# A change to a kernel

A Trainium2 kernel in Tile. Each change is traced through the code before it is run; then its result is given, and at the end why.

## The inputs

From the reference program:

~~~python
D_MODEL = 1024
BATCH = 1
SEQ = 512
DEPTH = 2
CTX_LEN = 256
GRID_W = 64
SGU_HEADS = 4
SGU_HEAD_DIM = 64
SGU_W = SGU_HEADS * SGU_HEAD_DIM
CHUNK = 128
FNET_GROUPS = 4
FNET_GROUP_DIM = 64
FNET_W = FNET_GROUPS * FNET_GROUP_DIM
MLA_HEADS = 4
QK_NOPE_DIM = 128
QK_ROPE_DIM = 64
QK_DIM = QK_NOPE_DIM + QK_ROPE_DIM
V_DIM = 128
Q_LORA = 256
KV_LORA = 128
MLA_W = MLA_HEADS * V_DIM
Q_BLOCK = 128
ROPE_THETA = 10000.0
OFF_U = 0
OFF_V = OFF_U + SGU_W
OFF_F = OFF_V + SGU_W
OFF_Q = OFF_F + FNET_W
OFF_KV = OFF_Q + Q_LORA
OFF_KR = OFF_KV + KV_LORA
IN_W = OFF_KR + QK_ROPE_DIM
MIX_W = SGU_W + FNET_W + MLA_W
N_EXPERTS = 16
EC_FACTOR = 2
D_EXPERT = 512
EPS = 1e-6
kernel_name = "hybrid_dit_sgu_fnet_mla_ecmoe"
_drawn_inputs = setup_inputs
def setup_inputs(seed: int = 0) -> dict:
    key = jax.random.key(seed)
    ks = jax.random.split(key, 22)
    def nrm(k, shape, scale):
        return jax.random.normal(k, shape, jnp.float32) * scale
    return {
        "x": nrm(ks[0], (BATCH, SEQ, D_MODEL), 1.0),
        "c": nrm(ks[1], (BATCH, D_MODEL), 1.0),
        "ctx": nrm(ks[2], (BATCH, CTX_LEN, D_MODEL), 1.0),
        "c_ctx": nrm(ks[3], (D_MODEL,), 1.0),
        "w_ada": nrm(ks[4], (DEPTH, D_MODEL, 6 * D_MODEL), 0.5 * D_MODEL ** -0.5),
        "b_ada": nrm(ks[5], (DEPTH, 6 * D_MODEL), 0.01),
        "w_in": nrm(ks[6], (DEPTH, D_MODEL, IN_W), D_MODEL ** -0.5),
        "sgu_norm": 1.0 + nrm(ks[7], (DEPTH, SGU_W), 0.01),
        "w_sgu": nrm(ks[8], (DEPTH, SGU_HEADS, CHUNK, CHUNK), CHUNK ** -0.5),
        "b_sgu": 1.0 + nrm(ks[9], (DEPTH, SGU_HEADS, CHUNK), 0.01),
        "q_lora_norm": 1.0 + nrm(ks[10], (DEPTH, Q_LORA), 0.01),
        "w_uq": nrm(ks[11], (DEPTH, Q_LORA, MLA_HEADS * QK_DIM), Q_LORA ** -0.5),
        "kv_lora_norm": 1.0 + nrm(ks[12], (DEPTH, KV_LORA), 0.01),
        "w_ukv": nrm(ks[13], (DEPTH, KV_LORA, MLA_HEADS * (QK_NOPE_DIM + V_DIM)), KV_LORA ** -0.5),
        "q_norm": 1.0 + nrm(ks[14], (DEPTH, QK_DIM), 0.01),
        "k_norm": 1.0 + nrm(ks[15], (DEPTH, QK_DIM), 0.01),
        "w_out": nrm(ks[16], (DEPTH, MIX_W, D_MODEL), MIX_W ** -0.5),
        "w_router": nrm(ks[17], (DEPTH, D_MODEL, N_EXPERTS), D_MODEL ** -0.5),
        "w_gate": nrm(ks[18], (DEPTH, N_EXPERTS, D_MODEL, D_EXPERT), D_MODEL ** -0.5),
        "w_up": nrm(ks[19], (DEPTH, N_EXPERTS, D_MODEL, D_EXPERT), D_MODEL ** -0.5),
        "w_down": nrm(ks[20], (DEPTH, N_EXPERTS, D_EXPERT, D_MODEL), D_EXPERT ** -0.5),
    }
def setup_inputs(seed=0):
    import zlib
    import numpy as np
    out = dict(_drawn_inputs(seed))
    spreads = {}
    factors = {'ctx': 4.679,
     'b_ada': 4.495,
     'sgu_norm': 8.0,
     'b_sgu': 8.0,
     'q_lora_norm': 8.0,
     'kv_lora_norm': 8.0,
     'q_norm': 8.0,
     'k_norm': 8.0}
    for name, (base, spread) in spreads.items():
        noise = np.random.default_rng([zlib.crc32(name.encode()), seed]).standard_normal(out[name].shape)
        drawn = base * np.exp(spread * noise) if base else spread * noise
        out[name] = __import__('jax').numpy.asarray(drawn.astype(out[name].dtype))
    for name, factor in factors.items():
        out[name] = (out[name] * factor).astype(out[name].dtype)
    return out
~~~

## The kernel

This version passes the check below. Parts that the changes do not touch are left out, as marked.

~~~python
import math
from contextlib import ExitStack
import numpy as np
import concourse.bass as bass
import concourse.tile as tile
from concourse import mybir
from concourse.masks import make_identity
from concourse._compat import with_exitstack
F32 = mybir.dt.float32
F32R = mybir.dt.float32r
BF16 = mybir.dt.bfloat16
I32 = mybir.dt.int32
U32 = mybir.dt.uint32
AF = mybir.ActivationFunctionType
OP = mybir.AluOpType
AX = mybir.AxisListType
PSUM = bass.MemoryType.PSUM
DRAM = bass.MemoryType.DRAM
EPS = 1e-6
NM = 258
PGW = 8 * NM
NPG = 18
NAW = 2
DEPTH_W = 4
NT4 = 6
NT2 = 7
FG2 = (3, 7)
FH = 1
PG = lambda l, p, a: p
AW = lambda l, p, a: a
A1 = lambda l, p, a: a if l else p
RP = {"W2": PG, "W3": AW, "four": AW, "Wuq": AW, "Wo": PG}
OV1 = 4
RQ = (0, 8, 8, 9)
OV2 = 0
XW = 4
KVS = lambda m, p, r, s, t: (m, p, r, s, t)
FS = 2
FG3 = 1
FX = 0
FQ = 1
FK = 2
@with_exitstack
def tile_hybrid_dit(ctx: ExitStack, tc: tile.TileContext, I: dict, out: bass.AP, mark=lambda s: None):
    nc = tc.nc
    D = 1024
    LT, CT = 4, 2
    NE = 16
    act, dve, pool, pe = nc.scalar, nc.vector, nc.gpsimd, nc.tensor
    cst = ctx.enter_context(tc.tile_pool(name="cst", bufs=1))
    pgp = ctx.enter_context(tc.tile_pool(name="pgp", bufs=NPG))
    wk = ctx.enter_context(tc.tile_pool(name="wk", bufs=2))
    st = ctx.enter_context(tc.tile_pool(name="st", bufs=4))
    ps = ctx.enter_context(tc.tile_pool(name="ps", bufs=1, space=PSUM))
    dr = ctx.enter_context(tc.tile_pool(name="dr", bufs=1, space=DRAM))
    uid = [0]
    def nm(s):
        uid[0] += 1
        return f"{s}{uid[0]}"
    def page(dt=F32):
        return pgp.tile([128, PGW], dt, tag="pg", name=nm("pg"), bufs=NPG)
    def awp(dt=F32):
        return pgp.tile([128, PGW], dt, tag="aw", name=nm("aw"), bufs=NAW)
    def psA():
        return ps.tile([128, 1024], F32, tag="A", name=nm("A"), bufs=2)
    def psB():
        return ps.tile([128, 512], F32, tag="B", name=nm("B"), bufs=4)
    def t4(dt=F32):
        return wk.tile([128, 1024], dt, tag="t4", name=nm("t4"), bufs=NT4)
    def t2(dt=F32):
        return wk.tile([128, 512], dt, tag="t2", name=nm("t2"), bufs=NT2)
    def small(w, dt=F32):
        return st.tile([128, w], dt, tag=f"s{w}", name=nm("s"), bufs=4 if w == 16 else 6)
    def ld(o, i):
        return nc.sync.dma_start(o, i)
    def f(ap):
        return ap.bitcast(F32)
    def copy(o, i, **k):
        act.activation(o, i, AF.Copy, **k)
    def sub(eng, lo, full, hi):
        eng.tensor_tensor(lo, full, f(hi), op=OP.subtract)
    def split(src, hi, lo, eng=None):
        copy(hi, src)
        sub(eng or dve, lo, src, hi)
    lastmm = [None]
    def mm(o, a, b, first, last):
        lastmm[0] = pe.matmul(o, a, b, start=first, stop=last, skip_group_check=True)
        return lastmm[0]
    def mm3(o, a, b, first, last):
        mm(o, a[0], b[0], first, False)
        mm(o, a[0], b[1], False, False)
        mm(o, a[1], b[0], False, last)
    def rms(o, ss, n):
        pool.tensor_scalar(o, ss, 1.0 / n, EPS, op0=OP.mult, op1=OP.add)
        e = mhalf[:, :o.shape[-1]]
        if len(o.shape) == 3:
            e = mhalf[:, :1].unsqueeze(1).to_broadcast(list(o.shape))
        pool.tensor_tensor(o, o, e, op=OP.pow)
    def sumsq(acc, src):
        j = t2(BF16) if src.shape[-1] <= 512 else wk.tile([128, 1024], BF16, tag="t2", name=nm("t2"), bufs=NT2)
        act.activation(j[:, :src.shape[-1]], src, AF.Square, accum_out=acc)
    ident = cst.tile([128, 128], F32, name="ident")
    make_identity(nc, ident)
    mhalf = cst.tile([128, 8], F32, name="mhalf")
    pool.memset(mhalf, -0.5)
    iota = cst.tile([128, 512], F32, name="iota")
    pool.iota(iota, pattern=[[1, 512]], base=0, channel_multiplier=0, allow_small_or_imprecise_dtypes=True)
    hcol = cst.tile([64, 1], F32, name="hcol")
    pool.memset(hcol[0:32], 0.0)
    pool.memset(hcol[32:64], 1.0)
    sel = cst.tile([128, 16], F32, name="sel")
    dve.tensor_tensor(sel, ident[:, 0:16], ident[:, 32:48], op=OP.add)
    dve.tensor_tensor(sel, sel, ident[:, 64:80], op=OP.add)
    dve.tensor_tensor(sel, sel, ident[:, 96:112], op=OP.add)
    ccol = cst.tile([128, 2, 8], F32, name="ccol")
    ld(ccol[:, 0, :], I["c"].rearrange("o (p j) -> p (o j)", j=8))
    ld(ccol[:, 1, :], I["c_ctx"].rearrange("(p j) -> p j", j=8))
    cT = cst.tile([128, 8, 32], F32, tag="k1", name="cT", bufs=1)
    pool.memset(cT, 0.0)
    act.activation(cT[:, :, 0:2].rearrange("p j s -> p s j"), ccol, AF.Silu)
    cols = {}
    rows = {}
    mod1 = {}
    mod2 = {}
    adps = {}
    def ada_load(l, hf, u, w):
        v = I["w_ada"][l].rearrange("(p j) n -> p j n", j=8)[:, 2 * u:2 * u + 2]
        for c in range(2):
            ld(w[:, 0:2048].rearrange("p (j c n) -> p j c n", j=2, c=2)[:, :, c],
               v[:, :, c * 1024 + hf * 512:c * 1024 + (hf + 1) * 512])
        return w
    def ada_half(l, hf, u, w, dep=None):
        if u == 0:
            adps[l, 0, hf] = psB()
        p = adps[l, 0, hf]
        for j in range(2):
            for q in range(4):
                x = mm(p[32 * q:32 * q + 32, 0:256], cT[:, 2 * u + j, :],
                       w[:, j * 1024 + q * 256:j * 1024 + (q + 1) * 256], u + j == 0, u + j == 4)
                if dep and j + q == 0:
                    after(x, dep)
        if u < 3:
            return
        if hf == 0:
            mod1[l] = cst.tile([128, 2, 48], F32, tag="mod1", name=f"mod1_{l}", bufs=2)
            mod2[l] = cst.tile([128, 2, 16], F32, tag="mod2", name=f"mod2_{l}", bufs=2)
        m = mod1[l]
        a = t2()
        copy(a[:, 0:256], p[:, 0:256])
        t = psB()
        for x in range(2):
            pe.transpose(t[:, x * 128:(x + 1) * 128], a[:, x * 128:(x + 1) * 128], ident)
        tv = t[:, 0:256].rearrange("p (b c r w) -> p b c r w", b=2, c=2, r=2)
        def part(v, c):
            return v.rearrange("p (c h r b) -> p c h b r", c=2, h=2, r=2)[:, c, hf]
        for s in range(2):
            for c in range(2):
                dve.tensor_tensor(part(m[:, s, 0:16], c), tv[:, :, c, :, s], part(cols[l][:, 7:23], c), op=OP.add)
        dve.tensor_scalar(m[:, :, 8 + 4 * hf:12 + 4 * hf], m[:, :, 8 + 4 * hf:12 + 4 * hf], 1.0, None, op0=OP.add)
    def ada_unit(l, g, j):
        if j == 0:
            adps[l, g] = psB()
        p = adps[l, g]
        w = awp()
        ld(w[:, 0:2048], I["w_ada"][l].rearrange("(p j) n -> p j n", j=8)[:, j, g * 2048:(g + 1) * 2048])
        for q in range(4):
            mm(p[32 * q:32 * q + 32, :], cT[:, j, :], w[:, q * 512:(q + 1) * 512], j == 0, j == 7)
        if j == 7:
            ada_finish(l, g)
# ... lines 170 to 203 left out
    def gate_b(g, l, which, s):
        for h in range(2):
            p = psB()
            for k in range(4):
                c = 16 + 8 * (which - 1) + 4 * h + k
                pe.transpose(p[:, k * 128:(k + 1) * 128], mod1[l][:, s, c:c + 1].to_broadcast([128, 128]), ident)
            if h:
                dve.tensor_copy(g[:, 512:1024], p)
            else:
                copy(g[:, 0:512], p)
    def gate_half(g, l, s):
        p = psB()
        for q in range(4):
            for k in range(4):
                c = 24 + 4 * (q % 2) + k
                mm(p[32 * q:32 * q + 32, k * 128:(k + 1) * 128], mod1[l][:, s, c:c + 1].to_broadcast([128, 32]),
                   ident, True, True)
        copy(g, p)
        return g
    def after(a, b):
        tc.add_manual_dep(a.ins, b.ins.name, mybir.DependencyInfo(mybir.DependencyClass.Sync,
                                                                  mybir.DependencyReason.DATA), reason="order")
    inflight = []
    def wload(o, i):
        d = ld(o, i)
        if len(inflight) >= DEPTH_W:
            after(d, inflight[-DEPTH_W])
        inflight.append(d)
    queue = []
    def fill(n):
        for _ in range(min(n, len(queue))):
            mark("+ada")
            queue.pop(0)()
            mark("-ada")
# ... lines 238 to 240 left out
    xc_d = dr.tile([256, 1024], F32, name="xc_d")
    xr_d = [dr.tile([512, 1024], F32, name="xr_d"), dr.tile([256, 1024], F32, name="xrc_d")]
    def load_cols(l):
        c = cst.tile([128, 71], F32, tag="colp", name=f"colp{l}", bufs=2)
        ld(c, I["colp"][l])
        cols[l] = c
    def load_rows(l, r, kn):
        def src(o, n):
            return bass.AP(tensor=I["rowp"].tensor, offset=I["rowp"].offset + l * 640 + o, ap=[[0, 128], [1, n]])
        ld(r, src(0, 512))
        ld(kn, src(512, 128))
        rows[l] = r
    def load_w(src, c0, n, scale=None, later=None, rp=page):
        K = src.shape[0] // 128
        kk = max(1, 2048 // n)
        W = []
        v = src.rearrange("(k p) n -> p k n", p=128)
        for i, k0 in enumerate(range(0, K, kk)):
            m = min(kk, K - k0)
            raw, hi, lo = rp(), page(F32R), page(F32R)
            rv = raw[:, 0:m * n].rearrange("p (k n) -> p k n", k=m)
            hm = m if later is None else m // 2
            for j in range(0, m, hm):
                ld(rv[:, j:j + hm], v[:, k0 + j:k0 + j + hm, c0:c0 + n])
            def fin(i=i, k0=k0, m=m, hi=hi, lo=lo, raw=raw, rv=rv):
                if scale is not None:
                    for j in range(m):
                        dve.tensor_scalar(rv[:, j], rv[:, j], scale[:, k0 + j:k0 + j + 1], None, op0=OP.mult)
                copy(hi[:, 0:m * n], raw[:, 0:m * n])
                sub(pool if i % 2 else dve, lo[:, 0:m * n], raw[:, 0:m * n], hi[:, 0:m * n])
            def part(j, eng, m=m, hi=hi, lo=lo, raw=raw):
                c = slice(j * n, (j + m // 2) * n)
                copy(hi[:, c], raw[:, c])
                sub(eng, lo[:, c], raw[:, c], hi[:, c])
# ... lines 275 to 282 left out
    def proj_k(o, H, L, a, W, k, K):
        mm3(o, (H[k][:, a * 128:(a + 1) * 128], L[k][:, a * 128:(a + 1) * 128]), W[k], k == 0, k == K - 1)
    def proj(o, H, L, a, W, fl=()):
        for k in range(len(W)):
            proj_k(o, H, L, a, W, k, len(W))
            if k in fl:
                fill(1)
    def steps(n, *stages):
        S = len(stages)
        def one(i):
            for z in range(S):
                if 0 <= i - z < n:
                    stages[z](i - z)
        return [lambda i=i: one(i) for i in range(n + S - 1)]
    def skew(n, *stages):
        for x in steps(n, *stages):
            x()
    def weave(*chains):
        todo = sorted(((j + 1) / len(c), i, j) for i, c in enumerate(chains) for j in range(len(c)))
        for _, i, j in todo:
            chains[i][j]()
    def rope(tab, src, a, dst, nh):
        cs, sn = tab[:, 0, a], tab[:, 1, a]
        b = t2()
        bv = b[:, 0:64 * nh].rearrange("p (h c z i) -> p h c z i", h=nh, c=2, z=2)
        sv = src.rearrange("p h (c z i) -> p h c z i", c=2, z=2)
        snv = sn.rearrange("p (c z i) -> p c z i", c=2, z=2)
        for z in range(2):
            for c in range(2):
                pool.tensor_tensor(bv[:, :, c, z], sv[:, :, c, 1 - z],
                                   snv[:, c, z].unsqueeze(1).to_broadcast([128, nh, 16]), op=OP.mult)
        dve.tensor_tensor(dst, src, cs.unsqueeze(1).to_broadcast([128, nh, 64]), op=OP.mult)
        dve.tensor_tensor(dst, dst, b[:, 0:64 * nh].rearrange("p (h e) -> p h e", h=nh), op=OP.add)
    def layer(l):
# ... lines 317 to 319 left out
        def tiles(ctx_too):
            return [(0, a) for a in range(LT)] + ([(1, a) for a in range(CT)] if ctx_too else [])
        mark("ln1")
        def ln1_load(s):
            n = CT if s else LT
            src = (c_d if s else x_d) if l == 0 else (xc_d if s else None)
            pgs = [page()[:, 0:2048].rearrange("p (a d) -> p a d", a=2) for _ in range(n // 2)]
            for a in range(n):
                if src is not None:
                    ld(pgs[a // 2][:, a % 2], src[a * 128:(a + 1) * 128, :])
            return pgs
        def ln1(s, pgs):
            n = CT if s else LT
            ss, r = small(4), small(4)
            for a in range(n):
                xa = xi = pgs[a // 2][:, a % 2]
                if l and s == 0:
                    xi = xres[a // 2][:, a % 2]
                sumsq(ss[:, a:a + 1], xi)
                rms(r[:, a:a + 1], ss[:, a:a + 1], D)
                dve.tensor_scalar(xa, xi, r[:, a:a + 1], None, op0=OP.mult)
        w1f = []
        if l == 0:
            load_cols(0)
            xl = ln1_load(0)
            wa = [ada_load(0, 0, u, page()) for u in range(4)]
            W1 = load_w(win, 768, 448, later=w1f)
            wb = [ada_load(0, 1, u, page()) for u in range(4)]
            xcx = ln1_load(1)
            ln1(0, xl)
# ... lines 350 to 360 left out
        HS = {}
        raws = {}
        pgl, pgc = page(), page()
        rope_t = pgc[:, 1024:1536].rearrange("p (c a d) -> p c a d", c=2, a=4)
        krs = pgc[:, 1536:1920].rearrange("p (i e) -> p i e", i=6)
# ... lines 366 to 390 left out
        def ht(s, i):
            mark("ht")
            if s not in HS:
                n = CT if s else LT
                HS[s] = ([], [])
                hl[s] = [page(F32R) for _ in range(n // 2)], [page(F32R) for _ in range(n // 2)]
            ht_step(s, xcx if s else xl, *hl[s], i)
        def g1(s, i):
            mark("ht")
            n = CT if s else LT
            nq = 0 if (last and s) else 256
            if s not in acc:
                if s:
                    acc[s] = [psB()[:, 0:nq + 192] for _ in range(2)]
# ... lines 405 to 411 left out
        def g1_post(s):
            n = CT if s else LT
            nq = 0 if (last and s) else 256
            for a in range(n):
                dst = (pgc if s else pgl)[:, a * 384:(a + 1) * 384]
                src = acc[s][a]
                dve.tensor_copy(dst[:, 256 - nq:384], src[:, 0:nq + 128])
                copy(krs[:, a + 4 * s], src[:, nq + 128:nq + 192])
                raws[s, a] = dst
        def squares(o, src, junk):
            n = src.shape[1]
            jv = junk[:, 0:n * src.shape[2]].rearrange("p (a e) -> p a e", a=n)
            act.activation(jv, src, AF.Square)
            return dve.reduce_sum(o, jv, axis=AX.X)
        def g1_sq(s):
            n = CT if s else LT
            rv3 = (pgc if s else pgl)[:, 0:384 * n].rearrange("p (a e) -> p a e", a=n)
            sl = slice(4 * s, 4 * s + n)
            squares(sskv[:, sl], rv3[:, :, 256:384], t2())
            if not (last and s):
                squares(ssq[:, sl], rv3[:, :, 0:256], t4())
            return squares(sskr[:, sl], krs[:, sl], t2())
        def consts():
            load_rows(l, pgl[:, 1536:2048], pgc[:, 1920:2048])
            ld(rope_t, I["rope"].rearrange("c (a p) d -> p c a d", p=128))
        if l == 0:
            def adb(u):
                mark("+ada")
                ada_half(0, 1, u, wb[u], lastmm[0])
                mark("-ada")
# ... lines 442 to 458 left out
            g1(0, 3)
            W2 = load_w(win, 0, 512, later=w2f, rp=RP["W2"](l, page, awp))
            consts()
            fill(FS)
# ... lines 463 to 468 left out
        else:
            ht(0, 0)
            consts()
            for k in range(8):
                if k < 7:
                    ht(0, k + 1)
                if k == 3:
                    W2 = load_w(win, 0, 512, later=w2f, rp=RP["W2"](l, page, awp))
                g1(0, k)
        rv, sv = small(8), small(8)
        up, vhi, vlo = page(), page(F32R), page(F32R)
        upv = up[:, 0:1536].rearrange("p (i e) -> p i e", i=6)
        vhv = vhi[:, 0:1536].rearrange("p (i e) -> p i e", i=6)
# ... lines 482 to 523 left out
        mark("G2")
        W3 = load_w(win, 512, 256, rp=RP["W3"](l, page, awp))
        g2(1, 1)
        for j in range(2, npair):
            g2(j, 0)
            g2(j, 1)
        mark("G3")
        fhi, flo = page(F32R), page(F32R)
        fhv = fhi[:, 0:1536].rearrange("p (i e) -> p i e", i=6)
        flv = flo[:, 0:1536].rearrange("p (i e) -> p i e", i=6)
# ... lines 534 to 543 left out
        cTp = {}
        kvpg = page(F32R)
        for s in (0, 1):
            n = CT if s else LT
            w = n * 128
            q_too = not (last and s)
            if q_too:
                rms(rq[:, 4 * s:4 * s + n], ssq[:, 4 * s:4 * s + n], 256)
# ... lines 552 to 558 left out
            def tpose(ft, hi, lo):
                t = psB()
                for a in range(n):
                    pe.transpose(t[:, a * 128:(a + 1) * 128], raws[s, a][:, ft * 128:(ft + 1) * 128], ident)
                split(t[:, 0:w], hi, lo)
                cTp[s, ft] = (hi, lo)
            if q_too:
                qpg = page(F32R)
                for ft in range(2):
                    tpose(ft, qpg[:, ft * w:(ft + 1) * w], qpg[:, (2 + ft) * w:(3 + ft) * w])
# ... lines 569 to 581 left out
        def lhs(s, ft, a):
            h_, l_ = cTp[s, ft]
            return h_[:, a * 128:(a + 1) * 128], l_[:, a * 128:(a + 1) * 128]
        yT = {}
        def ypages(s, k0, k1):
            n = CT if s else LT
            w = n * 128
            per = 1024 // w
            for k in range(k0, k1):
                if (k - k0) % per == 0:
                    p = page(F32R)
                o = ((k - k0) % per) * 2 * w
                yT[s, k] = (p[:, o:o + w], p[:, o + w:o + 2 * w])
        mark("sgu")
        ni = 4 if last else 6
        wsr = t2()
        dp = page(F32R)
        wsp = dp[:, 1024:2048]
        ld(wsr.rearrange("q (h p) -> q h p", h=4), I["w_sguT"][l].rearrange("h q p -> q h p"))
        split(wsr, wsp[:, 0:512], wsp[:, 512:1024])
        yav = upv
        def sgu_g(hp):
            mark("sgu")
            for z in range(2):
                t = psB()
                h = 2 * hp + z
                tv = t[:, 0:64 * ni].rearrange("p (i e) -> p i e", i=ni)
                mm3(tv, (wsp[:, h * 128:(h + 1) * 128], wsp[:, 512 + h * 128:512 + (h + 1) * 128]),
                    (vhv[:, 0:ni, h * 64:(h + 1) * 64], vlv[:, 0:ni, h * 64:(h + 1) * 64]), True, True)
                dve.scalar_tensor_tensor(yav[:, 0:ni, h * 64:(h + 1) * 64], tv, cols[l][:, h:h + 1],
                                         upv[:, 0:ni, h * 64:(h + 1) * 64], op0=OP.add, op1=OP.mult)
        def sgu_t(s):
            mark("sgu")
            n = CT if s else LT
            ypages(s, 0, 4)
            for k in range(2):
                t = psB()
                for a in range(n):
                    pe.transpose(t[:, a * 128:(a + 1) * 128], yav[:, 4 * s + a, k * 128:(k + 1) * 128], ident)
                split(t[:, 0:n * 128], *yT[s, k])
        mark("four")
        tr, th, tl = RP["four"](l, page, awp)(), page(F32R), page(F32R)
        ld(tr[:, 0:PGW].rearrange("p (c a m) -> p c a m", c=2, a=4), I["dftn"].rearrange("c (a p) m -> p c a m", p=128))
        copy(th, tr)
# ... lines 626 to 629 left out
        def tab(c, a, s):
            o = (c * 4 + a) * NM
            return [z[:, o:o + NM] if s == 0 else z[:, o:o + 260:2] for z in (th, tl)]
        def four_t1(s, T1, hf):
            mark("four")
            n = CT if s else LT
            m2 = 258 if s == 0 else 130
            d = T1[:, hf * 4 * m2:(hf + 1) * 4 * m2].rearrange("p (z c w) -> p z c w", z=2, c=2)
            for c in range(2):
                t = psB()
                for a in range(n):
                    i = 4 * s + a
                    mm3(t[:, 0:m2], (fhv[:, i, hf * 128:(hf + 1) * 128], flv[:, i, hf * 128:(hf + 1) * 128]),
                        tab(c, a, s), a == 0, a == n - 1)
                split(t[:, 0:m2], d[:, 0, c, 0:m2], d[:, 1, c, 0:m2])
        def four_y(s, T1, hf):
            mark("four")
            n = CT if s else LT
            N = n * 128
# ... lines 649 to 656 left out
            M = N // 2
# ... lines 658 to 663 left out
        for s in streams:
            def mk(s=s):
                T1s[s] = dp[:, 1024:PGW] if s else page(F32R)
                four_t1(s, T1s[s], 0)
            xs_ += [mk, lambda s=s: four_t1(s, T1s[s], 1)]
        for s in streams:
            xs_ += [lambda s=s: four_y(s, T1s[s], 0), lambda s=s: four_y(s, T1s[s], 1)]
        mark("Q")
        Wuq = load_w(I["w_uq"][l], 0, 768, cols[l][:, 4:6], rp=RP["Wuq"](l, page, awp))
        escl = {}
        qt_ = tiles(not last)
        qps, qns, qrs = {}, {}, {}
        ssq2 = st.tile([128, 6, 4], F32, tag="ssq2", name=nm("ssq2"), bufs=1)
        es_all = st.tile([128, 6, 4], F32, tag="es", name=nm("es"), bufs=1)
        lazy = {}
        def lp(key, n=1):
            if key not in lazy:
                lazy[key] = [page(F32R) for _ in range(n)]
            return lazy[key] if n > 1 else lazy[key][0]
        def tviews(s, isk):
            if s == 0:
                P = lp(("L", isk), 3)
# ... lines 686 to 690 left out
            P, CR = lp(("C", isk)), lp("CR")
# ... lines 692 to 695 left out
        def transposed6(src, s, a, isk):
# ... lines 697 to 700 left out
            if s == 0:
                PL = lp(("L", isk), 3)
                d = [PL[z][:, 0:2048].rearrange("p (u w) -> p u w", u=4)[:, :, c] for z in range(2)]
                e = [PL[2][:, z * 1024:(z + 1) * 1024].rearrange("p (u w) -> p u w", u=2)[:, :, c] for z in range(2)]
            else:
                PC, CR = lp(("C", isk)), lp("CR")
# ... lines 707 to 711 left out
        def q_mm(i):
            mark("Q")
            s, a = qt_[i]
            t = psA()
            for k in range(2):
                for h in range(2):
                    mm3(t[:, h * 512:h * 512 + 384], lhs(s, k, a),
                        (Wuq[k][0][:, h * 384:(h + 1) * 384], Wuq[k][1][:, h * 384:(h + 1) * 384]), k == 0, k == 1)
            qps[i] = t
# ... lines 721 to 735 left out
        def q_rope(i):
            s, a = qt_[i]
            if s == 0:
                rope(rope_t, qrs[i][:, 0:256].rearrange("p (h e) -> p h e", h=4), a,
                     qns[i][:, 512:768].rearrange("p (h e) -> p h e", h=4), 4)
        def q_t(i):
            s, a = qt_[i]
            transposed6(qns[i], s, a, 0)
        qs_ = steps(len(qt_), q_mm, q_post, q_rope, q_t)
        def addfill(c, n):
            return [lambda x=x: (x(), fill(n)) for x in c]
        QT, KT = {}, {}
        def q_end():
            nqt = len(qt_)
            rms(es_all[:, 0:nqt], ssq2[:, 0:nqt], 192)
            pool.tensor_scalar(es_all[:, 0:nqt], es_all[:, 0:nqt], 192.0 ** -0.5, 0.0, op0=OP.mult, op1=OP.add)
            for s in streams:
                QT[s] = tviews(s, 0)
        mark("kv")
        Vp = {}
        def kv_setup():
            wkr = t4()
            wkp = lp("wk")
            ld(wkr, I["w_ukv"][l])
            dve.tensor_scalar(wkr, wkr, cols[l][:, 6:7], None, op0=OP.mult)
            split(wkr, wkp[:, 0:1024], wkp[:, 1024:2048])
        ssk = st.tile([128, 6, 4], F32, tag="ssk", name=nm("ssk"), bufs=1)
        rk = st.tile([128, 6, 4], F32, tag="rk", name=nm("rk"), bufs=1)
# ... lines 764 to 766 left out
        def kv_mm(i):
            mark("kv")
            s, a = kt_[i]
            t = psA()
            wkp = lp("wk")
            for h in range(2):
                mm3(t[:, h * 512:(h + 1) * 512], lhs(s, 2, a),
                    (wkp[:, h * 512:(h + 1) * 512], wkp[:, 1024 + h * 512:1536 + h * 512]), True, True)
            kps[i] = t
        def kv_post(i):
            s, a = kt_[i]
            if i % 2 == 0:
                vpg[i // 2] = page(F32R)
            tv = kps[i].rearrange("p (h e) -> p h e", h=4)
            o = (i % 2) * 1024
# ... lines 782 to 797 left out
        def kv_rms(i):
            dve.tensor_scalar(ssk[:, i], ssk[:, i], sskr[:, i:i + 1], None, op0=OP.add)
            rms(rk[:, i], ssk[:, i], 192)
        def kv_sc(i):
            k = kns[i]
            k4 = k[:, 0:512].rearrange("p (h e) -> p h e", h=4)
            dve.tensor_tensor(k4, k4, rk[:, i].unsqueeze(2).to_broadcast([128, 4, 128]), op=OP.mult)
            pool.tensor_tensor(k[:, 512:768].rearrange("p (h e) -> p h e", h=4),
                               krs[:, i].unsqueeze(1).to_broadcast([128, 4, 64]),
                               rk[:, i].unsqueeze(2).to_broadcast([128, 4, 64]), op=OP.mult)
        def kv_t(i):
            s, a = kt_[i]
            transposed6(kns[i], s, a, 1)
        def kv_end():
            for s in (0, 1):
                KT[s] = tviews(s, 1)
# ... lines 814 to 817 left out
        def att_s(n):
            mark("att")
            s, h, a = units[n]
            for b in (0, 1):
                if b not in KT:
                    KT[b] = tviews(b, 1)
            t = psA()
            parts = [(t[:, 0:256], 1)] if s else [(t[:, 0:512], 0), (t[:, 512:768], 1)]
            for first, u, b in ((True, h, 0), (False, 4 + h // 2, 64 * (h % 2))):
                rr = slice(b, b + 64) if u >= 4 else slice(0, 128)
                for j, (qa, kb) in enumerate(((0, 0), (0, 1), (1, 0))):
                    for po, pi in parts:
                        mm(po, QT[s][u][qa][rr, a * 128:(a + 1) * 128], KT[pi][u][kb][rr, :],
                           first and j == 0, (not first) and j == 2)
            aS[n] = t
        def att_p(n):
            s, h, a = units[n]
            t = aS[n]
            W = 256 if s else 768
# ... lines 837 to 840 left out
            P = t4()
# ... lines 842 to 845 left out
        def att_t(n):
            s, h, a = units[n]
            nk = 2 if s else 6
            if a == 0:
                aT[s, h] = [awp(F32R) if j < 2 else page(F32R) for j in range(nk // 2)]
            for b in range(0, nk, 4):
                m = min(4, nk - b)
# ... lines 853 to 859 left out
        def att_v(n):
            s, h, a = units[n]
            N = CT if s else LT
# ... lines 863 to 869 left out
            for j in range(nk):
                v = aT[s, h][j // 2][:, 0:2048].rearrange("p (j z w) -> p j z w", j=2, z=2)
                V = Vp[j + 4 * s]
# ... lines 873 to 901 left out
        mark("wo")
        Wo = [load_w(I["w_out"][l], 512 * h, 512, rp=RP["Wo"](l, page, awp)) for h in range(2)]
        wr = t2()[:, 0:256].rearrange("p (k e) -> p k e", k=8)
        pool.memset(wr, 0.0)
        ld(wr[:, :, 0:16], I["w_router"][l].rearrange("(k p) e -> p k e", p=128))
        def modT(s, t, dst, w):
            m = mod2[l]
            for k in (0, 4, 1, 5, 2, 6, 3, 7):
                i = t[k // 4][:, (k % 4) * w:(k % 4 + 1) * w]
                if k < 4:
                    act.activation(dst(k), i, AF.Identity, scale=m[:, s, 8 + k:9 + k], bias=m[:, s, k:k + 1])
                else:
                    dve.tensor_scalar(dst(k), i, m[:, s, 8 + k:9 + k], m[:, s, k:k + 1], op0=OP.mult, op1=OP.add)
        WT = {}
        g1p = page()
        g2p = g1p if last else page()
        gate_b(g1p[:, 0:1024], l, 1, 0)
        if not last:
            gate_b(g1p[:, 1024:2048], l, 1, 1)
            gate_half(g2p[:, 0:512], l, 1)
        gb, gh = g2p[:, 1024:2048], g2p[:, 0:512]
        gate_b(gb, l, 2, 0)
        def wout_stages(s):
# ... lines 925 to 927 left out
            C = WT[s] = dict(ss=small(8), r=small(4))
# ... lines 929 to 933 left out
            else:
                wrs = cst.tile([128, 8, 32], F32, tag="k1", name=f"wrs{l}", bufs=1)
            bB = cst.tile([128, 16], F32, tag=f"bB{s}", name=nm("bB"), bufs=1)
# ... lines 937 to 942 left out
            C["rt"] = [st.tile([128, 64], F32, tag="rt", name=nm("rt"), bufs=4) for _ in range(2 if s else 4)]
            if l == 0 and s == 0:
                for z in range(2):
                    xres[z] = page()[:, 0:2048].rearrange("p (a d) -> p a d", a=2)
                for a in range(LT):
                    ld(xres[a // 2][:, a % 2], src[a * 128:(a + 1) * 128, :])
            if s:
                xc = page()[:, 0:2048].rearrange("p (a d) -> p a d", a=2)
                for a in range(n):
                    ld(xc[:, a], src[a * 128:(a + 1) * 128, :])
            for a in range(n):
                C["x", a] = xc[:, a] if s else xres[a // 2][:, a % 2]
            def w_mm(a, h, ks=range(8)):
                if 0 in ks:
                    C["t", a, h] = psA()[:, 0:512]
                for k in ks:
                    proj_k(C["t", a, h], ys[0], ys[1], a, Wo[h], k, 8)
            def w_add(a, h):
                xt, t = C["x", a], C["t", a, h]
                hs = slice(h * 512, (h + 1) * 512)
                u = t2()
                dve.tensor_tensor(u, t, g[:, hs], op=OP.mult)
                dve.tensor_tensor(xt[:, hs], xt[:, hs], u, op=OP.add)
                act.activation(t2()[:, 0:512], xt[:, hs], AF.Square, scale=1.0 / 32,
                               accum_out=C["ss"][:, 2 * a + h:2 * a + h + 1])
            def w_post(a):
                w_add(a, 1)
                xt = C["x", a]
                if s:
                    act.dma_start(xc_d[a * 128:(a + 1) * 128, :], xt)
                u = t4()
                ss, r = C["ss"][:, 2 * a:2 * a + 2], C["r"][:, a:a + 1]
                pool.tensor_scalar(r, ss[:, 0:1], ss[:, 1:2], EPS, op0=OP.add, op1=OP.add)
                pool.tensor_tensor(r, r, mhalf[:, 0:1], op=OP.pow)
                dve.tensor_scalar(u, xt, r, None, op0=OP.mult)
                pool.dma_start(xr_d[s][a * 128:(a + 1) * 128, :], u)
            def w_t(a, h):
                t = psB()
                for j in range(4):
                    pe.transpose(t[:, j * 128:(j + 1) * 128], C["x", a][:, (4 * h + j) * 128:(4 * h + j + 1) * 128], ident)
                hT = C["h", a] = t2()
                copy(hT, t)
            def w_l(a, h):
                for j in range(4):
                    z = mm(C["lg"][32 * j:32 * j + 32, a * 128:(a + 1) * 128], wrs[:, 4 * h + j, :],
                           C["h", a][:, j * 128:(j + 1) * 128], a == 0 and h == 0, h == 1)
                    if a == 0 and h == 0:
                        C["first", j] = z
                    elif h == 0:
                        after(z, C["first", j])
                if h:
                    C["lgs", a] = t2()[:, 0:128]
                    copy(C["lgs", a], C["lg"][:, a * 128:(a + 1) * 128])
            def w_s(a):
                t = C["rt", a] = psB()
                mm(t[:, 0:16], C["lgs", a], sel, True, True)
                mx, sm, z = small(1), small(1), small(16)
                C["af", a] = z
                dve.scalar_tensor_tensor(z, t[:, 0:16], C["r"][:, a:a + 1], bB, op0=OP.mult, op1=OP.add)
                dve.reduce_max(mx, z, axis=AX.X)
                dve.tensor_scalar(mx, mx, -1.0, None, op0=OP.mult)
                act.activation(z, z, AF.Exp, bias=mx, accum_out=sm)
                dve.reciprocal(sm, sm)
                dve.tensor_scalar(z, z, sm, None, op0=OP.mult)
            def w_f(a):
                t = C["rt", a]
                pe.transpose(t[0:16, 128:256], C["af", a], ident)
                dve.tensor_copy(C["aff"][0:16, a * 128:(a + 1) * 128], t[0:16, 128:256])
            return [dict(a=a, s=s, m=w_mm, add=w_add, post=w_post, t=w_t, l=w_l, s_=w_s, f=w_f) for a in range(n)]
        R = {}
        def top(s, c0, w, cap, q0=0, q1=9):
            aff = WT[s]["aff"]
            b2 = WT[s]["b2"][0:16]
            aa = [aff[0:16, c0:c0 + w], b2[:, 0:w]]
            vals, xf = (z[0:16, 0:cap] for z in WT[s]["rt"][2 * (c0 > 0):2 * (c0 > 0) + 2])
            ix = b2[:, 256:256 + cap].bitcast(U32)
            for q in range(q0, min(q1, cap // 8)):
                v8 = vals[:, 8 * q:8 * q + 8]
                dve.max(v8, aa[q % 2])
                if q < cap // 8 - 1:
                    dve.match_replace(aa[(q + 1) % 2], v8, aa[q % 2], -1.0)
                dve.max_index(ix[:, 8 * q:8 * q + 8], v8, aa[q % 2])
            if q1 < cap // 8:
                return
            if c0:
                dve.tensor_scalar(xf, ix, float(c0), None, op0=OP.add)
            else:
                dve.tensor_copy(xf, ix)
            return vals, xf
        def router_a(s, *q):
            R[s] = top(s, 0, 256, 32 if s else 64, *q)
        def lab(x):
            mark("wout%d" % x["s"])
        def w_head(T):
            for i, x in enumerate(T):
                lab(x)
                x["m"](x["a"], 0)
                x["add"](x["a"], 0)
                if i:
                    y = T[i - 1]
                    y["t"](y["a"], 0)
                    y["l"](y["a"], 0)
        def w_tail(T, done):
            y = z = None
            for i, x in enumerate(T):
                lab(x)
                a = x["a"]
                x["m"](a, 1, range(0, 3))
                if z:
                    z["f"](z["a"])
                    done(z)
                    lab(x)
                if i == 0:
                    T[-1]["t"](T[-1]["a"], 0)
                if y:
                    y["t"](y["a"], 1)
                x["m"](a, 1, range(3, 5))
                if i == 0:
                    T[-1]["l"](T[-1]["a"], 0)
                if y:
                    y["l"](y["a"], 1)
                x["m"](a, 1, range(5, 7))
                if y:
                    y["s_"](y["a"])
                x["m"](a, 1, range(7, 8))
                x["post"](a)
                z, y = y, x
            y["t"](y["a"], 1)
            z["f"](z["a"])
            done(z)
            y["l"](y["a"], 1)
            y["s_"](y["a"])
            y["f"](y["a"])
            done(y)
        def done(x):
            s, a = x["s"], x["a"]
            if s:
                if a == 1:
                    router_a(1)
                    router_b(1)
                    prep(1, 0)
                    loads_gu(0)
                    loads_d(0)
                    loads_gu(1)
            elif a:
                router_a(0, RQ[a - 1], RQ[a])
        def router_m(s):
            va, xa = R[s]
            vb, xb = top(s, 256, 256, 64)
            rv, rx = vb[:, ::-1], xb[:, ::-1]
            m = t2()[0:16]
            mk, dx = m[:, 0:64], m[:, 64:128]
            dve.tensor_tensor(dx, xa, rx, op=OP.subtract)
            dve.tensor_tensor(mk, va, rv, op=OP.is_ge)
            dve.tensor_tensor(dx, dx, mk, op=OP.mult)
            dve.tensor_tensor(xa, dx, rx, op=OP.add)
            dve.tensor_tensor(va, va, rv, op=OP.max)
        def router_b(s):
            va, xa = R[s]
            cap = 32 if s else 64
            tk = t2()[0:16]
            t = psB()
            gc = cst.tile([128, 16], F32, tag=f"gc{s}", name=nm("gc"), bufs=1)
            ig = cst.tile([64, 16], I32, tag=f"ig{s}", name=nm("ig"), bufs=1)
            sc = ig
            def spread(i, src):
                v = tk[:, i * 128:(i + 1) * 128]
                dve.tensor_copy(v.rearrange("p (q c) -> p q c", c=cap),
                                src.unsqueeze(1).to_broadcast([16, 128 // cap, cap]))
                pe.transpose(t[:, 16 * i:16 * i + 16], v, ident[0:16, 0:16])
            spread(1, xa)
            dve.tensor_copy(ig, t[0:64, 16:32])
            if s:
                sc = cst.tile([64, 16], I32, tag="isc", name=nm("isc"), bufs=1)
                dve.tensor_scalar(sc, t[0:64, 16:32], 2.0, hcol, op0=OP.mult, op1=OP.add)
            spread(0, va)
            for o in (0, 16):
                dve.tensor_copy(gc[0:64, o // 2:o // 2 + 8], t[0:64, o:o + 16:2])
                dve.tensor_copy(gc[64:128, o // 2:o // 2 + 8], t[64:128, o + 1:o + 16:2])
            R[s] = (gc, ig, sc)
        Wt = {}
        M = {}
        def wpages(names, p, kt):
            kk = kt // 2
            n = 2048 // kk
            for z in range(2):
                for name, i in ((name, i) for name in names for i in range(2)):
                    g = awp() if (kt == 4 and z == 1) else page()
                    wload(g[:, 0:2048], I[name][l, 2 * p + i].rearrange("(p k) n -> p (k n)", k=kt)
                          [:, z * 2048:(z + 1) * 2048])
                    for k in range(kk):
                        Wt[name, p, i, z * kk + k] = g[:, k * n:(k + 1) * n]
        def loads_gu(p):
            if p < 8:
                mark("moe")
                wpages(("w_gate", "w_up"), p, 8)
        def loads_d(p):
            if p < 8:
                mark("moe")
                wpages(("w_down",), p, 4)
        xc2 = xc_d.rearrange("n (h d) -> (n h) d", h=2)
        def prep(s, p):
            ig = R[s][1]
            xg = t4()
            if s == 0:
                for i in range(2):
                    e = 2 * p + i
                    pool.indirect_dma_start(out=xg[64 * i:64 * i + 64], out_offset=None, in_=xr_d[0],
                                            in_offset=bass.IndirectOffsetOnAxis(ap=ig[:, e:e + 1], axis=0))
            else:
                for i in range(4):
                    e = 2 * p + i
                    pool.indirect_dma_start(out=xg[32 * i:32 * i + 32], out_offset=None, in_=xr_d[1],
                                            in_offset=bass.IndirectOffsetOnAxis(ap=ig[0:32, e:e + 1], axis=0))
            M["xg", s, p] = xg
        def prep_t(s, p):
            xg = M["xg", s, p]
            t = [psB(), psB()]
            for k in (0, 4, 1, 5, 2, 6, 3, 7):
                pe.transpose(t[k // 4][:, (k % 4) * 128:(k % 4 + 1) * 128], xg[:, k::8], ident)
            xs = t4()
            modT(s, t, lambda k: xs[:, k * 128:(k + 1) * 128], 128)
            M["xs", s, p] = xs
            if s:
                M["xs", s, p + 1] = xs
        def gu(s, p):
            xs = M["xs", s, p]
            if s == 0:
                t = psA()
                for z, name in enumerate(("w_gate", "w_up")):
                    for k in range(8):
                        for i in range(2):
                            mm(t[64 * i:64 * i + 64, z * 512:(z + 1) * 512],
                               xs[:, k * 128 + 64 * i:k * 128 + 64 * i + 64], Wt[name, p, i, k], k == 0, k == 7)
                hd = t2()
                act.activation(hd, t[:, 0:512], AF.Silu)
                dve.tensor_tensor(hd, hd, t[:, 512:1024], op=OP.mult)
            else:
                t = psB()
                for k in range(8):
                    for q in range(4):
                        i = q % 2
                        b = k * 128 + 64 * (p % 2) + 32 * i
                        mm(t[32 * q:32 * q + 32], xs[:, b:b + 32], Wt["w_up" if q >= 2 else "w_gate", p, i, k],
                           k == 0, k == 7)
                hd = t2()
                act.activation(hd[64:128], t[0:64], AF.Silu)
                dve.tensor_tensor(hd[64:128], hd[64:128], t[64:128], op=OP.mult)
            M["hd", s, p] = hd
        def th_(s, p):
            hd = M["hd", s, p]
            t = psB()
            r = slice(64, 128) if s else slice(0, 128)
            w = 64 if s else 128
            for k in range(4):
                pe.transpose(t[:, k * w:(k + 1) * w], hd[r, k::4], ident[r, r])
            hT = t2()
            copy(hT[:, 0:4 * w], t[:, 0:4 * w])
            M["hT", s, p] = hT
        def dn(s, p):
            hT = M["hT", s, p]
            gc, ig, sc = R[s]
            t = psB() if s else psA()
            if s == 0:
                for k in range(4):
                    for h in range(2):
                        for i in range(2):
                            mm(t[64 * i:64 * i + 64, h * 512:(h + 1) * 512],
                               hT[:, k * 128 + 64 * i:k * 128 + 64 * i + 64],
                               Wt["w_down", p, i, k][:, h * 512:(h + 1) * 512], k == 0, k == 3)
                yh, yl = t4(F32R), t4(F32R)
                for h in range(2):
                    hs = slice(h * 512, (h + 1) * 512)
                    dve.scalar_tensor_tensor(t[:, hs], t[:, hs], gc[:, p:p + 1], gb[:, hs], op0=OP.mult, op1=OP.mult)
                copy(yh, t)
                sub(dve, yl, t, yh)
                oh = t2(F32R)
                dve.tensor_scalar(oh, iota, gc[:, 8 + p:9 + p], None, op0=OP.is_equal)
                M["y", p] = (yh, yl, oh)
                return
            for k in range(4):
                for q in range(4):
                    i, h = q // 2, q % 2
                    mm(t[32 * q:32 * q + 32, 0:512], hT[:, k * 64 + 32 * i:k * 64 + 32 * i + 32],
                       Wt["w_down", p, i, k][:, h * 512:(h + 1) * 512], k == 0, k == 3)
            y = t2()
            dve.scalar_tensor_tensor(y, t[:, 0:512], gc[:, p:p + 1], gh, op0=OP.mult, op1=OP.mult)
            for i in range(2):
                e = 2 * p + i
                pool.indirect_dma_start(out=xc2, out_offset=bass.IndirectOffsetOnAxis(ap=sc[:, e:e + 1], axis=0),
                                        in_=y[64 * i:64 * i + 64], in_offset=None, compute_op=OP.add)
        def scat(p):
            yh, yl, oh = M["y", p]
            for a in range(LT):
                xa = xres[a // 2][:, a % 2]
                for h in range(2):
                    hs = slice(h * 512, (h + 1) * 512)
                    t = psB()
                    o1 = oh[:, a * 128:(a + 1) * 128]
                    mm(t, o1, yh[:, hs], True, False)
                    mm(t, o1, yl[:, hs], False, True)
                    dve.tensor_tensor(xa[:, hs], xa[:, hs], t, op=OP.add)
                if last and p == 7:
                    ld(out_d[a * 128:(a + 1) * 128, :], xa)
        if not last:
            T = wout_stages(1) + wout_stages(0)
            w_head(T)
            w_tail(T, done)
            prep_t(1, 0)
            mark("wout0")
            router_m(0)
            mark("moe")
            gu(1, 0)
            th_(1, 0)
            dn(1, 0)
            mark("wout0")
            router_b(0)
        else:
            mark("wout0")
            T = wout_stages(0)
            w_head(T)
            w_tail(T, done)
            loads_gu(0)
            loads_gu(1)
            mark("wout0")
            router_m(0)
            router_b(0)
        mark("moe")
        if last:
            loads_d(0)
            prep(0, 0)
            prep(0, 1)
            prep_t(0, 0)
            gu(0, 0)
            for p in range(8):
                loads_gu(p + 2)
                loads_d(p + 1)
                if p + 1 < 8:
                    prep_t(0, p + 1)
                if p + 2 < 8:
                    prep(0, p + 2)
                if p + 1 < 8:
                    gu(0, p + 1)
                th_(0, p)
                dn(0, p)
                if p:
                    scat(p - 1)
            scat(7)
        else:
            prep(0, 0)
            prep(0, 1)
            prep_t(0, 0)
            gu(0, 0)
            for p in range(8):
                loads_gu(p + 2)
                loads_d(p + 1)
                if p + 1 < 8:
                    prep_t(0, p + 1)
                if p + 2 < 8:
                    prep(0, p + 2)
                if p % 2 == 0 and p + 2 < 8:
                    prep(1, p + 2)
                if p + 1 < 8:
                    gu(0, p + 1)
                th_(0, p)
                dn(0, p)
                if p % 2 == 1 and p + 1 < 8:
                    prep_t(1, p + 1)
                if p + 1 < 8:
                    gu(1, p + 1)
                if p:
                    th_(1, p)
                    dn(1, p)
                if p:
                    scat(p - 1)
            scat(7)
    for l in range(2):
        if l:
            for hf in range(2):
                for u in range(4):
                    queue.append(lambda hf=hf, u=u: ada_half(1, hf, u, ada_load(1, hf, u, awp())))
        for g in (1, 2):
            for j in range(8):
                queue.append(lambda l=l, g=g, j=j: ada_unit(l, g, j))
    layer(0)
    layer(1)
    mark(f"free {tile.free_sbuf_bytes_per_partition(tc)}")
def _consts():
    n = np.arange(512)
    f32 = np.float32
    half = 16
    freqs = f32(10000.0) ** (-np.arange(half, dtype=f32) / f32(half))
    rope = np.zeros((2, 512, 64), f32)
    for c, pos in enumerate((n // 64, n % 64)):
        ang = (pos.astype(f32)[:, None] * freqs.astype(f32)).astype(f32).astype(np.float64)
        rope[0, :, c * 32:c * 32 + 16] = np.cos(ang)
        rope[0, :, c * 32 + 16:c * 32 + 32] = np.cos(ang)
        rope[1, :, c * 32:c * 32 + 16] = -np.sin(ang)
        rope[1, :, c * 32 + 16:c * 32 + 32] = np.sin(ang)
    m = np.arange(NM)
    a = 2 * np.pi * ((n[:, None] * m[None]) % 512) / 512
    dftn = np.stack([np.cos(a), np.sin(a)]).astype(f32)
    k = np.arange(64)
    b = 2 * np.pi * ((k[:, None] * k[None]) % 64) / 64
    dftd = np.zeros((4, 128, 128), f32)
    for s, ntok in enumerate((512, 256)):
        for c, fn in enumerate((np.cos, np.sin)):
            v = fn(b) / math.sqrt(64 * ntok)
            dftd[2 * s + c, :64, :64] = v
            dftd[2 * s + c, 64:, 64:] = v
    return {"rope": rope, "dftn": dftn, "dftd": dftd}
def _arrays(inputs):
    a = {k: np.asarray(v) for k, v in inputs.items()}
    o = {n: a[n] for n in ("x", "c", "ctx", "c_ctx", "w_ada", "w_in", "w_uq", "w_ukv", "w_out",
                           "w_router", "w_gate", "w_up", "w_down")}
    o["w_sguT"] = np.ascontiguousarray(a["w_sgu"].transpose(0, 1, 3, 2))
    cp = []
    for l in range(2):
        cp.append(np.concatenate([a["b_sgu"][l].T, a["q_lora_norm"][l].reshape(2, 128).T,
                                  a["kv_lora_norm"][l].reshape(1, 128).T, a["b_ada"][l].reshape(48, 128).T,
                                  a["b_ada"][l, 3072:4096].reshape(128, 8),
                                  a["b_ada"][l, 4096:5120].reshape(128, 8)], axis=1))
    o["colp"] = np.ascontiguousarray(np.stack(cp))
    o["rowp"] = np.ascontiguousarray(np.concatenate([a["sgu_norm"], a["q_norm"], a["k_norm"][:, 128:],
                                                         a["k_norm"][:, :128]], axis=1))
    o.update(_consts())
    return {k: np.ascontiguousarray(v) for k, v in o.items()}
_OUTS = [((1, 512, 1024), "float32")]
def kernel(**inputs):
    import concourse.bacc as _bacc
    import concourse.tile as _tile
    from concourse.bass_utils import run_bass_kernel_spmd as _run
    nc = _bacc.Bacc("TRN2", target_bir_lowering=False, num_devices=1)
    arrays, args = {}, {}
    for name, a in _arrays(inputs).items():
        arrays[f"in_{name}_dram"] = a
        args[name] = nc.dram_tensor(f"in_{name}_dram", a.shape, mybir.dt.from_np(a.dtype), kind="ExternalInput").ap()
    shape, dtype = _OUTS[0]
    o = nc.dram_tensor("out_0_dram", shape, mybir.dt.from_np(np.dtype(dtype)), kind="ExternalOutput").ap()
    with _tile.TileContext(nc) as tc:
        tile_hybrid_dit(tc, args, o)
    r = _run(nc, [arrays], core_ids=[0])
    return r.results[0]["out_0_dram"]
~~~

## The check

Each version is built for the chip and then run in the instruction-level simulator with its race detector on. The run must end, and the outputs must be finite and agree with the reference within bounds. A version can fail by a data race, a semaphore race, a deadlock, NaN or inf, wrong values, a read of memory that it has not written, or a refusal by the build. The simulator fills memory that was never written with NaN and refuses most reads of bytes that still belong to an earlier tile. Tile gives a tile its slot at its first write; tiles of one tag take their slots in the order in which the code first writes them, while other ready work may be reordered; a deadlock over slots is found when the kernel is built.

## Change 1, to the kernel above

~~~diff
--- before.py
+++ after.py
@@ -40,6 +40,9 @@
 FX = 0
 FQ = 1
 FK = 2
+AW0 = 0
+AW1 = 2
+LG1 = 0
 @with_exitstack
 def tile_hybrid_dit(ctx: ExitStack, tc: tile.TileContext, I: dict, out: bass.AP, mark=lambda s: None):
     nc = tc.nc
@@ -1081,7 +1084,7 @@
                     router_a(1)
                     router_b(1)
                     prep(1, 0)
-                    loads_gu(0)
+                    loads_gu(0, AW0)
                     loads_d(0)
                     loads_gu(1)
             elif a:
@@ -1122,20 +1125,21 @@
             R[s] = (gc, ig, sc)
         Wt = {}
         M = {}
-        def wpages(names, p, kt):
+        def wpages(names, p, kt, aw=0):
             kk = kt // 2
             n = 2048 // kk
             for z in range(2):
                 for name, i in ((name, i) for name in names for i in range(2)):
-                    g = awp() if (kt == 4 and z == 1) else page()
+                    g = awp() if (kt == 4 and z == 1) or aw > 0 else page()
+                    aw -= 1
                     wload(g[:, 0:2048], I[name][l, 2 * p + i].rearrange("(p k) n -> p (k n)", k=kt)
                           [:, z * 2048:(z + 1) * 2048])
                     for k in range(kk):
                         Wt[name, p, i, z * kk + k] = g[:, k * n:(k + 1) * n]
-        def loads_gu(p):
+        def loads_gu(p, aw=0):
             if p < 8:
                 mark("moe")
-                wpages(("w_gate", "w_up"), p, 8)
+                wpages(("w_gate", "w_up"), p, 8, aw)
         def loads_d(p):
             if p < 8:
                 mark("moe")
@@ -1261,9 +1265,13 @@
             mark("wout0")
             T = wout_stages(0)
             w_head(T)
+            if LG1:
+                loads_gu(0, AW1)
+                loads_gu(1)
             w_tail(T, done)
-            loads_gu(0)
-            loads_gu(1)
+            if not LG1:
+                loads_gu(0, AW1)
+                loads_gu(1)
             mark("wout0")
             router_m(0)
             router_b(0)
~~~

### Trace

1. The diff, hunk by hunk.
   - Constants: `AW0 = 0`, `AW1 = 2`, `LG1 = 0`, at module level.
   - `done`: `loads_gu(0)` becomes `loads_gu(0, AW0)`, in the layer 0 path.
   - `wpages`: new argument `aw=0`. The choice becomes `awp() if (kt == 4 and z == 1) or aw > 0 else page()`, then `aw -= 1`. This touches tags "aw" (2 slots) and "pg" (18 slots).
   - `loads_gu`: takes `aw=0` and passes it on with `kt` 8.
   - Last-layer branch: the two load calls are guarded by `LG1`, and the first gets `AW1`.
   - No PSUM bank, compute operand or hand-written semaphore is altered.

2. Names and scope. `AW0`, `AW1` and `LG1` are module globals, and the existing lambda is called `AW`, so nothing printed is shadowed. `aw` is a parameter of `wpages`, so `aw -= 1` rebinds a local that is set on every call. `done` uses `loads_gu`, which is assigned further down in `layer`, but `done` runs only inside `w_tail`, after that definition. The names resolve.

3. Layer 0. `loads_gu(0, 0)` gives `aw > 0` false on the first trip, and then -1, -2 down to -8. With `kt` 8 the first clause is false too. All eight tiles are pages, as before. `loads_d` starts with `aw` 0: z=0 gives two pages and z=1 gives two aw tiles. Layer 0 is unchanged, and so are the loop calls `loads_gu(p + 2)`.

4. Where the loads stand in layer 1. `if LG1:` is false and `if not LG1:` is true, so both calls run once, after `w_tail(T, done)`. Each key of `Wt` for p=0 and p=1 is still set before `gu`. In the last layer `done(x)` sees s=0 only, so it makes no load.

5. `wpages` in layer 1 at p=0, by hand. Trip 1 (z=0, w_gate, i=0): aw=2, aw tile. Trip 2 (z=0, w_gate, i=1): aw=1, aw tile. Trip 3 (z=0, w_up, i=0): aw=0, page. Trip 8 (z=1, w_up, i=1): aw=-5, page. The result is two aw tiles and six pages.

6. Shape of the moved tiles. `awp()` gives `[128, PGW]`, with PGW = 8 * 258 = 2064 F32, exactly as `page()` does. The load writes `g[:, 0:2048]`. With kk=4 and n=512, the slices for k=0..3 end at 2048. `gu` reads `Wt["w_gate", 0, i, 0..3]`, all inside the written bytes and of width 512. The dtype is F32 as before. Both operands of these matmuls stay in SBUF at partition 0, so the row position is unaltered.

7. Who held the aw slots before? In `att_t`, `aT[s, h] = [awp(F32R) if j < 2 else page(F32R) ...]` takes both for each head, and `att_v` reads them. Could a w_gate load overwrite the last head's aT? The tiles are of one tag, so the new tile gets its slot only after a release that depends on every accessor of the old one. The DMA therefore waits for those matmuls. `Wo` uses `RP["Wo"]`, which is `PG`, so it takes no aw slot. Parts of `att_t`, `att_v` and `wout_stages` are left out and are not guessed at; any aw use there would be under the same release tracking.

8. Next aw users. After the two w_gate tiles come the two z=1 tiles of `loads_d(0)`. Question: do these close a cycle, since `loads_d(0)` stands before `gu(0, 0)` in the code? The w_down z=1 loads need both w_gate z=0 tiles released, so they need the matmuls of `gu(0, 0)`. That call needs the eight weight tiles of p=0, all loaded earlier, and `M["xs", 0, 0]`. The latter comes from `prep_t`, hence from `prep(0, 0)`, an `indirect_dma_start` on the gpsimd queue that reads `xr_d[0]` and `ig`. `xr_d` is written by `pool.dma_start`. None of these needs w_down. `gu(0, 0)` also needs one "A" slot and a t2 slot, whose earlier users are the out projection, the router and `w_add`. No path leads back to w_down.

9. Does the sync queue itself block? Loads on it after w_down z=1 are `loads_gu(2)` and `loads_d(1)`. `gu(0, 0)` reads neither. The final `ld(out_d...)` comes only at p == 7. A stalled w_down load delays those but holds nothing that `gu(0, 0)` waits for. PE work behind a late tile can still be ordered by readiness, and in code order `gu(0, 0)` already precedes `th_(0, 0)` and `dn(0, 0)`, the first reader of w_down.

10. The `after(d, inflight[-DEPTH_W])` chain. Each load waits on the one four places back. For w_down z=1 that is a load of `loads_gu(1)`: the order is gu(0) numbers 1-8, gu(1) 9-16, d(0) 17-20, so 19 waits on 15 and 20 on 16. Loads 9-16 do not need w_down. All edges of this chain point backwards in code order, so the chain alone closes no cycle.

11. Page pressure. Long-lived pages in the last layer are two of `xres` and one of `g1p` (= `g2p`), which makes 3. Before the change: 3 + 8 + 8 = 19 against 18, so the last load of `loads_gu(1)` already waited for a release by `gu(0, 0)`. After it: 3 + 6 + 8 = 17 fits. The first w_down page makes 18, and the second waits for a w_up or later w_gate page that `gu(0, 0)` releases. The same reader frees both tags. Total SBUF does not grow, as no `bufs` changed.

12. Steady state. After `gu(0, 0)` aw holds w_down p=0 z=1, read by `dn(0, 0)`. `loads_d(1)` z=1 waits for that, while `gu(0, 1)` stands in between and needs only gu(1) pages. For p=1 `loads_d(2)` waits on `dn(0, 1)` in the same way. At p=7, `loads_gu(9)` and `loads_d(8)` do nothing. From p=1 on, the aw pattern equals the former one.

13. Early start. The w_gate loads may now begin during `w_tail`, since aw is free after attention. They read only the DRAM input, and their target is guarded by step 7. The SBUF they fill is used by nobody else.

14. Weighing. No fault is found. The riskiest new access is the write of w_down p=0 z=1 into the slots of w_gate p=0 z=0. It is ordered by the tile release after `gu(0, 0)`, and `mm(t[64 * i:64 * i + 64, ...], ..., Wt[name, p, i, k], ...)` depends on nothing from that write. Arithmetic is unchanged. The forecast is a pass, with a small remainder for left-out lines.

Verdict before the run: it passes the check (chance of passing: 95 in 100).

### Result

The version passed the check.

## Why change 1 passed

A near version deadlocked:

~~~text
DeadlockException: Deadlock detected!
Tile aw681_3692 (needed by I-3693, InstDMACopy from kernel.py::78) is waiting for a slot of tag 'aw' of pool 'pgp' (bufs=2); all of that tag's slots are held by aw671_3672, aw672_3674.
If the tiles on a line above must be live at the same time, raise bufs= for their tag or give some of them another tag.
  line 1390, in kernel: with _tile.TileContext(nc) as tc:
~~~

From that version to this one:

~~~diff
--- before.py
+++ after.py
@@ -41,5 +41,5 @@
 FQ = 1
 FK = 2
-AW0 = 2
+AW0 = 0
 AW1 = 2
 LG1 = 0
~~~

The easiest break is two w_gate tiles and two w_down tiles sharing the 2 slots of tag "aw". `AW0 = 0` keeps layer 0 safe: `loads_gu(0, AW0)` takes only pages there.

With `AW0 = 2`, `done` gives tiles 671 and 672 to w_gate, 673 to 678 to six pages, and 679 and 680 to w_down z=0. Tile 681 is then the first w_down z=1 tile. This count fits the message: aw681 waits, aw671 and aw672 hold. The message does not name the rest of the cycle. Likely it is this: the slots free only after `gu(0, 0)` has read them, yet layer 0 runs `dn(1, 0)` first, and it needs w_down z=1. Its `y = t2()` must be first written before `tk = t2()` of `router_b(0)`, which yields the `ig` that `prep(0, 0)` and so `gu(0, 0)` need.

The deciding rule comes from the stated check: one tag's tiles are first written in code order, and a slot is given at the first write.

In layer 1 `AW1 = 2` stays safe. `router_b(0)`, `prep(0, 0)` and `gu(0, 0)` need no w_down, and its first reader, `dn(0, 0)`, comes later.

The trace in hindsight. The forecast was right. Step 8 decided it, with step 3: layer 1 has no w_down reader before `gu(0, 0)`, and layer 0 keeps all eight tiles in pages. 

The page count of step 11 recounts to 19 before and 17 after. Step 3 did not ask what `AW0 = 2` would do in layer 0, which this version did not require. Step 7 rested partly on left-out lines of `att_t`, `att_v` and `wout_stages`; the pass settles for the build and simulator that no attention tile blocks these slots. It settles nothing about the chip, which was not run.

To carry over. When a weight load moves to a tag with few slots, find the next tiles of that tag and check that none is read before, or by tag order held ahead of, the last reader of the moved tiles, separately in each layer's order of calls.
